# A change to a kernel

A Trainium2 kernel in raw Bass. Each change is traced through the code before it is run; then its result is given, and at the end why.

## The inputs

From the reference program:

~~~python
D_MODEL = 1024
BATCH = 1
SEQ = 1024
DEPTH = 1
DEC_BATCH = 8
DEC_SEQ = 4
PAST_LEN = 1024
PAGE_SIZE = 128
HEAD_DIM = 64
A_HEADS = 8
A_KV_HEADS = 2
A_GROUP = A_HEADS // A_KV_HEADS
IDX_HEADS = 8
IDX_DIM = 64
TOPK_MAX = 256
B_HEADS = 4
N_GROUPS = 3
DILATED_GROUPS = ((128, 1), (512, 4), (2048, 16))
MEM_TOKENS = 256
MEM_HEADS = 4
D_FF = ((8 * D_MODEL // 3 + 255) // 256) * 256
ROPE_THETA = 10000.0
RMS_EPS = 1e-6
BLOCK_Q = 128
A_Q = A_HEADS * HEAD_DIM
A_KV = A_KV_HEADS * HEAD_DIM
IDX_Q = IDX_HEADS * IDX_DIM
B_W = B_HEADS * HEAD_DIM
MEM_W = MEM_HEADS * HEAD_DIM
IN_SPLITS = (A_Q, A_KV, A_KV, IDX_Q, IDX_DIM, IDX_HEADS) + (B_W,) * (3 * N_GROUPS) + (D_MODEL, D_MODEL)
D_IN = sum(IN_SPLITS)
SPLIT_OFFSETS = tuple(int(c) for c in np.cumsum(IN_SPLITS)[:-1])
ATTN_SCALE = HEAD_DIM ** -0.5
IDX_SCALE = (IDX_HEADS * IDX_DIM) ** -0.5
kernel_name = "hybrid_dsa_dilated_gated_decoder_step"
~~~

The reference program's inputs, by name, type and shape:

~~~text
x_prompt: float32 [1, 1024, 1024]
x_sample: float32 [8, 4, 1024]
mem_prompt: float32 [1, 256, 1024]
cache_attn_kv: float32 [1, 80, 128, 2, 2, 64]
cache_idx_k: float32 [1, 80, 128, 64]
cache_win1_kv: float32 [1, 8, 128, 2, 4, 64]
cache_win2_kv: float32 [1, 8, 512, 2, 4, 64]
cache_win3_kv: float32 [1, 8, 1024, 2, 4, 64]
cache_mem_kv: float32 [1, 8, 256, 2, 4, 64]
page_table: int32 [8, 8]
g_mix: float32 [1, 1024]
w_in: float32 [1, 1024, 5704]
w_br_a: float32 [1, 512, 1024]
w_br_b: float32 [1, 256, 1024]
w_out: float32 [1, 1024, 1024]
g_mem: float32 [1, 1024]
w_mem_q: float32 [1, 1024, 256]
w_mem_kv: float32 [1, 1024, 512]
w_mem_o: float32 [1, 256, 1024]
g_ffn: float32 [1, 1024]
w_ffn_in: float32 [1, 1024, 5632]
w_ffn_out: float32 [1, 2816, 1024]
g_final: float32 [1024]
~~~

## The kernel

This version passes the check below. Parts that the changes do not touch are left out, as marked.

~~~python
import numpy as np
import concourse.bass as bass
from concourse import mybir
from contextlib import ExitStack
F32 = mybir.dt.float32
F32R = mybir.dt.float32r
I32 = mybir.dt.int32
ALU = mybir.AluOpType
ACT = mybir.ActivationFunctionType
AX = mybir.AxisListType.X
P = 128
D = 1024
# ... lines 13 to 15 left out
DB, DS = 8, 4
NS = DB * DS
# ... lines 18 to 23 left out
HD = 64
AH, AKV = 8, 2
IH = 8
BH = 4
# ... lines 28 to 42 left out
PICKED = -3.0e38
PICKED_BELOW = -2.0e38
NEG = -1.0e30
PROJ = [("qi", C_QI, 256, 4), ("qki", C_QI + 256, 328, 5), ("a0", 0, 384, 6), ("a1", 384, 384, 4)]
for _g in range(3):
    PROJ += [(f"b{_g}0", C_B + ZB * _g, 384, 6), (f"b{_g}1", C_B + ZB * _g + 384, 384, 2)]
GATES = [("gate", C_GATE + 384 * m, min(384, D_IN - C_GATE - 384 * m), 0) for m in range(6)]
COLS = PROJ + GATES
RAW = 2
NIDX = 2
STEPS = [(n, i, None) for n in range(len(PROJ)) for i in range(TILES)]
for _n in range(len(PROJ), len(COLS)):
    STEPS += [(_n, m, third) for m in range(COLS[_n][2] // P) for third in range(3)]
FIRST_STEP = [min(s for s, st in enumerate(STEPS) if st[0] == n) for n in range(len(COLS))] + [len(STEPS)]
SEL_TILES = list(range(TOPK // P, NT))
PAIRS = [(i, hp) for i in reversed(SEL_TILES) for hp in range(IH // 2)]
PAIR_AT = {FIRST_STEP[NIDX] + 1 + p: p for p in range(len(PAIRS))}
SAMPLE_FROM = FIRST_STEP[NIDX] + 2 + len(PAIRS)
PAGES_AT = {SAMPLE_FROM + 2 * b: b for b in range(DB + 1)}
SUM_AT = SAMPLE_FROM + 2 * DB + 2
EARLY = 8
GATE_FROM = FIRST_STEP[len(PROJ)]
WIN_UNITS = [(g, b) for g in range(3) for b in range(DB)]
WIN_RES = (1, DS, DS)
WIN_KEYS = (P, P, HD)
LOADS_AT = {}
for _u in range(len(WIN_UNITS)):
    LOADS_AT.setdefault(GATE_FROM + 3 * _u // 2 - 4, []).append(_u)
# ... lines 71 to 77 stand in the diff
for _i in SEL_TILES:
    SEL_OFF[_i] = _o
    _o += (_i + 1) * P
SEL_OFF["s"] = _o
NKS = PAST + NS
SEL_COLS = _o + NKS
def constants():
    c = {}
    c["ident"] = np.eye(P, dtype=np.float32)
    half = HD // 2
    inv = (10000.0 ** (-np.arange(half) / half)).astype(np.float32)
    pos = np.concatenate([np.arange(SEQ), PAST + np.tile(np.arange(DS), DB)]).astype(np.float32)
    ang = (pos[:, None] * inv[None, :]).astype(np.float32)
    cos, sin = np.cos(ang).astype(np.float32), np.sin(ang).astype(np.float32)
    rope = np.zeros((TP, 2 * HD), np.float32)
    rope[:T] = np.concatenate([cos, cos, -sin, sin], axis=1)
    c["rope"] = rope
    q, k = np.arange(P)[:, None], np.arange(P)[None, :]
    c["tri_idx"] = np.where(k <= q, 0.0, MASKED).astype(np.float32)
    cur = np.where(k <= q, 0.0, NEG)
    prev = np.where(k >= q, 0.0, NEG)
    two = np.where((k <= q) & (k // HD == q // HD), 0.0, NEG)
    c["att_mask"] = np.concatenate([prev, cur, two], axis=1).astype(np.float32)
    b, t = np.arange(NS) // DS, np.arange(NS) % DS
    c["new_idx"] = np.where((b[:, None] == b[None]) & (t[None] <= t[:, None]), 0.0, MASKED).astype(np.float32)
    r = np.arange(2 * P)
    c["row_sel"] = (r[:, None] // IH == np.arange(NS)[None]).astype(np.float32).reshape(2, P, NS).transpose(1, 0, 2).reshape(P, 2 * NS).copy()
    c["row_exp"] = (np.arange(NS)[:, None] == r[None] // IH).astype(np.float32)
    row = np.arange(P)
    c["head_mask"] = np.concatenate([(row[:, None] % AH // 4 == np.arange(AKV)[None]), (row[:, None] % BH == np.arange(BH)[None])],
                                    axis=1).astype(np.float32)
    qb, qt = row // 16, row // 4 % DS
# ... lines 110 to 117 left out
def alloc(nc, ctx):
# ... lines 119 to 123 left out
    def sem(name):
        handles.append(nc.alloc_semaphore(name))
        return handles[-1]
    ctx.callback(lambda: (nc.clear_and_free_semaphores(handles), nc.all_engine_barrier()))
    return sb, ps, sem
def project_and_select(nc, d, sel, spare):
    ctx = ExitStack()
    with ctx:
        sb, ps, sem = alloc(nc, ctx)
# ... lines 133 to 140 left out
        ident = sb("ident1", [P, P])
        rope = sb("rope", [P, TILES, 2 * HD])
        z = sb("z", [P, 3, 384])
        rot = sb("rot", [P, 2, 384])
        tri = spare
        qi_t = sb("qi_t", [P, 4, (NT - 2) * P])
        ki_t = sb("ki_t", [P, TP])
        wi = sb("wi", [P, TILES, IH])
        wi_s = sb("wi_s", [P, TILES, IH])
        relu = sb("relu", [P, 4, D])
        m8 = sb("m8", [P, 3, 8])
        pages = sb("pages", [1, DB * NPG], I32)
        new_idx = sb("new_idx", [NS, NS])
        row_sel = sb("row_sel", [P, 2, NS])
        w_rows = sb("w_rows", [P, 2])
        qis_row = sb("qis_row", [P, 2, HD])
        qis_t = sb("qis_t", [HD, 2, P])
        ki_page = gain[:, :].rearrange("p (u j e) -> p u j e", u=2, j=NPG)
        kis_t = x_in[0:HD, :, :]
        flat_relu, flat_qi, flat_rope, flat_rot = [x[:, :, :].rearrange("p a b -> p (a b)") for x in (relu, qi_t, rope, rot)]
        q_near = relu
        k_near = x_in
        k_new = relu[0:NS, 3, 0:3 * 256].rearrange("p (g c) -> p g c", g=3)
        v_new = relu[0:3 * NS, 3, 768:1024]
        q_exp = gain[:, 0:768].rearrange("p (g h e) -> p g h e", g=3, h=BH)
        q_near_t = ki_t[:, 0:768].rearrange("p (g c r) -> p g c r", g=3, c=2)
        k_new_t = ki_t[:, 768:960].rearrange("p (g c r) -> p g c r", g=3, c=2)
        q_near_row = ki_t[:, 960:1152].rearrange("p (g e) -> p g e", g=3)
        win = flat_rope[:, 0:512]
# ... lines 170 to 176 stand in the diff
        pz = ps("pz", [P, 2, 512])
        pt = ps("pt", [P, 2, 512])
        big = ps("big", [P, 2, 1024])
        s_const = sem("s_const")
        s_x = [sem(f"s_x{u}") for u in range(2)]
        s_raw = [sem(f"s_raw{u}") for u in range(RAW)]
        s_whi = sem("s_whi")
        s_wlo = sem("s_wlo")
        s_ssq = sem("s_ssq")
        s_mean = sem("s_mean")
        s_sqrt = sem("s_sqrt")
        s_dve = sem("s_dve")
        s_xn = sem("s_xn")
        s_xt = sem("s_xt")
        s_nhi = sem("s_nhi")
        s_nlo = sem("s_nlo")
        s_pad = sem("s_pad")
        s_z = sem("s_z")
        s_zev = sem("s_zev")
        s_pool = sem("s_pool")
        s_rot = sem("s_rot")
        s_store = [sem(f"s_store{u}") for u in range(3)]
        s_zt = sem("s_zt")
        s_ztev = sem("s_ztev")
        s_wi = sem("s_wi")
        s_wis = sem("s_wis")
        s_dot = sem("s_dot")
# ... lines 204 to 209 left out
        s_kptev = sem("s_kptev")
        s_sdot = sem("s_sdot")
        s_srelu = sem("s_srelu")
        s_qst = sem("s_qst")
        s_qstev = sem("s_qstev")
        s_wsel = sem("s_wsel")
        s_ssum = sem("s_ssum")
        s_snew = sem("s_snew")
        s_scs = sem("s_scs")
        s_max = sem("s_max")
        s_near = [sem(f"s_near{u}") for u in range(3)]
        s_knear = [sem(f"s_knear{u}") for u in range(2)]
        s_vnear = [sem(f"s_vnear{u}") for u in range(4)]
        s_new = sem("s_new")
        s_mul = sem("s_mul")
        s_half = sem("s_half")
        s_quart = sem("s_quart")
        s_logit = sem("s_logit")
        s_qexp = sem("s_qexp")
        s_newt = sem("s_newt")
        s_newev = sem("s_newev")
        s_newlog = sem("s_newlog")
        s_lt = sem("s_lt")
        s_soft = sem("s_soft")
        s_e = sem("s_e")
        s_diff = sem("s_diff")
        s_w = sem("s_w")
# ... lines 237 to 243 stand in the diff
            if b < 2:
                sp.wait_ge(s_xn, TILES)
            else:
                sp.wait_ge(s_kpt, b - 1)
            for j in range(NPG):
                pg = sp.value_load(pages[0:1, b * NPG + j:b * NPG + j + 1], min_val=0, max_val=d["n_phys"] - 1)
                sp.dma_start(ki_page[:, b % 2, j, :], d["cache_idx_k"][bass.ds(pg, 1), :, :].rearrange("a p e -> (a p) e")).then_inc(s_kpage[b % 2], 16)
        def unit_rows(g, b):
            c = d["cache_win"][g][b]
            if g == 0:
                return c[0:P, :].unsqueeze(1)
            v = c.rearrange("(j r) c -> j r c", r=GROUPS[g][1])
            return v[:, 0:DS, :]
        def tokens(x, k, i):
            return n_all[x][:, k * T + i * P:k * T + i * P + P]
        def w_half(n, j):
            _, c0, nc_, _ = COLS[n]
            return d["w_in"][0, 4 * P * j:4 * P * (j + 1), c0:c0 + nc_].rearrange("(k p) c -> p k c", p=P)
        def rows(i):
            return (i * P, NS if i == NT else P)
        def stores(s):
            n, i, third = STEPS[s]
            kind, c0, ncol, _ = COLS[n]
            u = s % 3
            if third is not None:
                f = c0 - C_GATE + i * P
                return [(d["gates"][f:f + P, third * THIRD:(third + 1) * THIRD], z[:, u, 0:THIRD])]
# ... lines 271 to 273 left out
            def add(dst, a, b):
                out.append((dst, z[0:r, u, a:b]))
            if kind == "qi" and samp:
                add(d["z_qi"][:, 0:256], 0, 256)
            if kind == "qki":
                add(d["new_idx_k_sample"] if samp else d["new_idx_k_prompt"][r0:r0 + r, :], 256, 320)
                if samp:
                    add(d["z_qi"][:, 256:512], 0, 256)
                    out.append((d["z_wi"], wi[0:NS, NT, :]))
# ... lines 283 to 306 left out
        for s in range(len(STEPS)):
            count[s % 3] += 16 * len(stores(s))
            stored.append(count[s % 3])
        stored_all = list(count)
        dots = [(i, 2 * hp + e) for i, hp in PAIRS for e in range(2)]
        with nc.Block() as block:
            @block.sync
            def _(sp):
# ... lines 315 to 323 left out
                def load_half(n, j):
# ... lines 325 to 328 left out
                    sp.dma_start(w_raw[:, f % RAW, :, 0:COLS[n][2]], w_half(n, j)).then_inc(s_raw[f % RAW], 16)
                def load_near(u):
                    g, b = WIN_UNITS[u]
# ... lines 332 to 337 left out
                    if u >= 3:
                        sp.wait_ge(s_logit, u - 2)
                    sp.dma_start(q_near[:, u % 3, :], d["z_qb"][g][b * DS:(b + 1) * DS, :].rearrange("t c -> (t c)").partition_broadcast(P)).then_inc(s_near[u % 3], 16)
# ... lines 341 to 343 left out
                    sp.dma_start(k_near[0:WIN_KEYS[g], u % 2, 0:WIN_RES[g] * 256].rearrange("p (r c) -> p r c", c=256),
                                 src[:, :, 0:256]).then_inc(s_knear[u % 2], 16)
                def load_new():
# ... lines 347 to 353 left out
                    for g in range(3):
# ... lines 355 to 357 left out
                        sp.dma_start(v_new[NS * g:NS * g + NS, :], new[:, 512:768]).then_inc(s_new, 16)
                def load_values(u):
                    g, b = WIN_UNITS[u]
                    if u == 2:
                        sp.wait_ge(s_mul, len(WIN_UNITS))
                    if u >= 4:
                        sp.wait_ge(s_read, u - 3)
                    src = unit_rows(g, b)
                    sp.dma_start(v_near[u % 4][0:WIN_KEYS[g], 0:WIN_RES[g] * 256].rearrange("p (r c) -> p r c", c=256),
# ... lines 367 to 394 left out
                for s in range(FIRST_STEP[NIDX], len(STEPS)):
# ... lines 396 to 401 left out
                    if s == GATE_FROM + 4:
# ... lines 403 to 406 left out
                    if n + 2 < len(COLS) and k in (3, 6):
                        load_half(n + 2, k // 3 - 1)
                for u in range(4, len(WIN_UNITS)):
# ... lines 410 to 413 left out
            def _(act):
                def split_hi(n, j):
                    f = 2 * n + j
                    w = COLS[n][2]
# ... lines 418 to 429 left out
                def hi_norm(i):
                    r0, r = rows(i)
                    act.wait_ge(s_xt, i + 1)
                    for u in range(2):
                        a = act.activation(n_hi[:, 4 * u:4 * u + 4, r0:r0 + r], big[:, i % 2, 512 * u:512 * u + 512].rearrange("p (k c) -> p k c", c=P)[:, :, 0:r], ACT.Copy)
                    a.then_inc(s_nhi, 1)
                def evac(s):
# ... lines 437 to 444 left out
                    w = COLS[n][2]
                    if COLS[n][0] == "qki":
# ... lines 447 to 464 left out
                def store(s):
# ... lines 466 to 470 left out
                    if COLS[n][0] == "qki":
# ... lines 472 to 474 left out
                def step(s):
# ... lines 476 to 479 left out
                    if n + 1 < len(COLS) and k in (min(2, last), min(5, last)):
# ... lines 481 to 505 left out
                    step(s)
                def relu_pair(p):
                    i, hp = PAIRS[p]
                    n = (i + 1) * P
                    for e in range(2):
                        j = 2 * p + e
                        act.wait_ge(s_dot, p + 1)
                        if j >= 4:
                            act.wait_ge(s_acc, j - 3)
                        act.activation(relu[:, j % 4, 0:n], big[:, e, 0:n], ACT.Relu).then_inc(s_relu, 1)
                def take_pages(b):
                    act.wait_ge(s_kpt, b + 1)
                    if b >= 2:
                        act.wait_ge(s_sdot, b - 1)
                    act.activation(kis_t[:, b % 2, :], pt[0:HD, :, :].rearrange("p a c -> p (a c)"), ACT.Copy).then_inc(s_kptev, 1)
                def take_new():
                    act.wait_ge(s_newt, 1)
                    act.activation(ki_t[:, 0:768], big[:, 0, 0:768], ACT.Copy)
                    act.activation(ki_t[:, 768:960], pt[:, 1, 0:6 * NS], ACT.Copy).then_inc(s_newev, 1)
                def exp_near():
                    act.wait_ge(s_soft, 1)
                    for g in range(3):
                        c, w = P * g, WIN_KEYS[g]
                        act.activation(probs[:, c:c + w], probs[:, c:c + w], ACT.Exp, scale=-1.0, bias=st[:, 2, g:g + 1], accum_out=st[:, 3, g:g + 1])
                        c = 384 + NS * g
                        e = act.activation(probs[:, c:c + NS], probs[:, c:c + NS], ACT.Exp, scale=-1.0, bias=st[:, 2, g:g + 1], accum_out=st[:, 4, g:g + 1])
                    e.then_inc(s_e, 1)
                    act.wait_ge(s_diff, 1)
# ... lines 534 to 542 stand in the diff
                    act.activation(srelu[:, u, 0:PAST], big[:, u, :], ACT.Relu).then_inc(s_srelu, 1)
                for s in range(FIRST_STEP[NIDX], len(STEPS)):
                    n, i, third = STEPS[s]
                    k = s - FIRST_STEP[n]
                    last = FIRST_STEP[n + 1] - FIRST_STEP[n] - 1
                    evac(s)
                    if n + 1 < len(COLS):
                        if last < 5:
                            if k == last:
                                split_hi(n + 1, 0)
                                split_hi(n + 1, 1)
                        elif k in (2, 5):
                            split_hi(n + 1, 0 if k == 2 else 1)
                    if s < FIRST_STEP[NIDX] + 2:
                        evac_t(s - 2)
                    if s in PAIR_AT:
                        relu_pair(PAIR_AT[s])
                    if s == SAMPLE_FROM - 1:
                        act.wait_ge(s_qst, 1)
                        act.activation(qis_t[:, :, :], pt[0:HD, 0, 0:2 * P].rearrange("p (a c) -> p a c", a=2), ACT.Copy).then_inc(s_qstev, 1)
                    if s in PAGES_AT:
                        b = PAGES_AT[s]
                        if b < DB:
                            take_pages(b)
                        if b in (4, 8):
                            relu_past(b // 4 - 1)
                    if s == SUM_AT - 1:
                        act.wait_ge(s_snew, 1)
                        for u in range(2):
                            a = act.activation(srelu[:, u, PAST:NKS], pt[:, 0, u * NS:(u + 1) * NS], ACT.Relu)
                        a.then_inc(s_srelu, 1)
                    if SUM_AT <= s < SUM_AT + 3:
                        c = s - SUM_AT
                        act.wait_ge(s_ssum, c + 1)
                        o = SEL_OFF["s"] + c * THIRD
                        act.activation(sel[0:NS, o:o + THIRD], pt[0:NS, 1, 0:THIRD], ACT.Copy).then_inc(s_scs, 1)
                    if s == NEW_AT:
                        take_new()
                    if s == LOGITS_AT + 1:
                        exp_near()
# ... lines 583 to 595 stand in the diff
                    f = 2 * n + j
                    w = COLS[n][2]
                    pool.wait_ge(s_whi, f + 1)
                    pool.tensor_tensor(w_lo[:, n % 2, 4 * j:4 * j + 4, 0:w], w_raw[:, f % RAW, :, 0:w],
                                       w_hi[:, n % 2, 4 * j:4 * j + 4, 0:w].bitcast(F32), ALU.subtract).then_inc(s_wlo, 1)
                done = [0]
                def rotate(s):
                    n, i, _ = STEPS[s]
                    nh = COLS[n][3]
                    u = s % 3
                    pool.wait_ge(s_zev, s + 1)
                    if s:
                        pool.wait_ge(s_rot, s)
                    zh = z[:, u, 0:nh * HD].rearrange("p (h a e) -> p h a e", h=nh, a=2)
                    a = rot[:, 0, 0:nh * HD].rearrange("p (h e) -> p h e", h=nh)
                    b = rot[:, 1, 0:nh * HD].rearrange("p (h a e) -> p h a e", h=nh, a=2)
                    cos = rope[:, i, 0:HD].unsqueeze(1).broadcast_to([P, nh, HD])
                    nsin = rope[:, i, HD:HD + 32].unsqueeze(1).broadcast_to([P, nh, 32])
                    psin = rope[:, i, HD + 32:2 * HD].unsqueeze(1).broadcast_to([P, nh, 32])
                    pool.tensor_tensor(a, z[:, u, 0:nh * HD].rearrange("p (h e) -> p h e", h=nh), cos, ALU.mult)
                    pool.tensor_tensor(b[:, :, 0, :], zh[:, :, 1, :], nsin, ALU.mult)
                    pool.tensor_tensor(b[:, :, 1, :], zh[:, :, 0, :], psin, ALU.mult).then_inc(s_pool, 1)
                    done[0] += 1
                    pool.wait_ge(s_pool, done[0])
                    add = pool.tensor_tensor(z[:, u, 0:nh * HD], rot[:, 0, 0:nh * HD], rot[:, 1, 0:nh * HD], ALU.add)
                    if COLS[n][0] == "qki":
                        add = pool.tensor_tensor(z[:, u, 320:384], rot[:, 0, 256:320], rot[:, 1, 256:320], ALU.add)
# ... lines 623 to 629 left out
                    n, i, _ = STEPS[s]
                    if i == 3:
                        split_lo(n + 1, 0)
                    if i == 6:
                        split_lo(n + 1, 1)
                    rotate(s)
                def products(u):
                    g, b = WIN_UNITS[u]
                    w, res = WIN_KEYS[g], WIN_RES[g]
                    x = q_near[0:w, u % 3, :]
                    k = k_near[0:w, u % 2, 0:res * 256].rearrange("p (t c) -> p t c", c=256)
                    pool.wait_ge(s_near[u % 3], 16 * (u // 3 + 1))
                    pool.wait_ge(s_knear[u % 2], 16 * (u // 2 + 1))
                    if g == 0:
                        k = k.broadcast_to([w, DS, 256])
                    if u:
                        pool.wait_ge(s_quart, u)
                    pool.tensor_tensor(x.rearrange("p (t c) -> p t c", c=256), k, x.rearrange("p (t c) -> p t c", c=256), ALU.mult).then_inc(s_mul, 1)
                    y = x.rearrange("p (r e) -> p r e", e=HD)
                    pool.wait_ge(s_mul, u + 1)
                    pool.tensor_tensor(y[:, :, 0:32], y[:, :, 0:32], y[:, :, 32:64], ALU.add).then_inc(s_half, 1)
                    pool.wait_ge(s_half, u + 1)
                    pool.tensor_tensor(y[:, :, 0:16], y[:, :, 0:16], y[:, :, 16:32], ALU.add).then_inc(s_quart, 1)
                u = 0
                for n in range(len(PROJ) + 1, len(COLS) + 1):
                    for j in range(2):
                        for _ in range(2):
# ... lines 657 to 662 stand in the diff
                        if u < len(WIN_UNITS):
                            products(u)
                            u += 1
            @block.vector
            def _(dve):
                own = [0]
                def chain(ins):
                    own[0] += 1
                    ins.then_inc(s_dve, 1)
                    dve.wait_ge(s_dve, own[0])
                def mean(i):
                    r0, r = rows(i)
                    dve.wait_ge(s_ssq, i + 1)
                    dve.tensor_scalar(stat[0:r, i, 2:3], stat[0:r, i, 0:1], 1.0 / D, EPS, ALU.mult, ALU.add).then_inc(s_mean, 1)
                def normed(i):
                    r0, r = rows(i)
                    dve.wait_ge(s_sqrt, i + 1)
                    chain(dve.reciprocal(stat[0:r, i, 0:1], stat[0:r, i, 1:2]))
                    dve.scalar_tensor_tensor(out=x_in[0:r, i % 2, :], in0=x_in[0:r, i % 2, :], scalar=stat[0:r, i, 0:1],
                                             in1=gain[0:r, :], op0=ALU.mult, op1=ALU.mult).then_inc(s_xn, 1)
                def lo_norm(i):
                    r0, r = rows(i)
                    dve.wait_ge(s_nhi, i + 1)
                    for u in range(2):
                        a = dve.tensor_tensor(n_lo[:, 4 * u:4 * u + 4, r0:r0 + r],
                                              big[:, i % 2, 512 * u:512 * u + 512].rearrange("p (k c) -> p k c", c=P)[:, :, 0:r],
                                              n_hi[:, 4 * u:4 * u + 4, r0:r0 + r].bitcast(F32), ALU.subtract)
                    a.then_inc(s_nlo, 1)
                dve.wait_ge(s_const, 16 * 6)
                mean(0)
                normed(0)
                mean(1)
                normed(1)
# ... lines 696 to 752 left out
                for rnd in range(ROUNDS - len(WIN_UNITS)):
                    best(("s", 3, 2), rnd)
                for u, (g, b) in enumerate(WIN_UNITS):
                    best(("s", 3, 2), ROUNDS - len(WIN_UNITS) + u)
                    w = WIN_KEYS[g]
                    dve.wait_ge(s_quart, u + 1)
                    dve.tensor_reduce(logit_t[0:w, g, b * 16:b * 16 + 16], q_near[0:w, u % 3, :].rearrange("p (r e) -> p r e", e=HD)[:, :, 0:16],
                                      AX, ALU.add).then_inc(s_logit, 1)
                    if u == 6:
                        dve.wait_ge(s_new, 16 * 11)
                        for h in range(BH):
# ... lines 764 to 766 left out
                for g in range(3):
                    c, w = P * g, WIN_KEYS[g]
# ... lines 769 to 785 left out
                for g in range(3):
                    c, w = P * g, WIN_KEYS[g]
# ... lines 788 to 792 left out
            def _(pe):
                def turn_x(i):
# ... lines 795 to 799 left out
                    for k in range(KC):
                        t = pe.transpose(big[:, i % 2, k * P:k * P + r], x_in[0:r, i % 2, k * P:(k + 1) * P], ident[0:r, 0:r])
                    t.then_inc(s_xt, 1)
                def project(s):
                    n, i, third = STEPS[s]
                    w = COLS[n][2]
# ... lines 806 to 850 left out
                def dot_pair(p):
# ... lines 852 to 856 left out
                    for c in range(0, n, 512):
                        w = min(512, n - c)
                        for e in range(2):
                            lo = e * HD
                            m = pe.matmul(big[:, e, c:c + w], qi_t[lo:lo + HD, hp, (i - 2) * P:(i - 1) * P],
# ... lines 862 to 877 left out
                def dot_pages(b):
# ... lines 879 to 882 left out
                    for e in range(2):
                        m = pe.matmul(big[r:r + 32, u, 512 * e:512 * e + 512], qis_t[:, u, r:r + 32], kis_t[:, b % 2, 512 * e:512 * e + 512],
# ... lines 885 to 900 left out
                def turn_new():
                    pe.wait_ge(s_qexp, 1)
                    pe.wait_ge(s_scs, 3)
                    for g in range(3):
                        for c in range(2):
                            k = 2 * g + c
                            pe.transpose(big[:, 0, k * P:(k + 1) * P], q_exp[:, g, 2 * c:2 * c + 2, :].rearrange("p h e -> p (h e)"), ident[:, :])
                    for g in range(3):
                        for c in range(2):
                            k = NS * (2 * g + c)
                            t = pe.transpose(pt[:, 1, k:k + NS], k_new[:, g, c * P:(c + 1) * P], ident[0:NS, 0:NS])
                    t.then_inc(s_newt, 1)
                def dot_near_new():
                    pe.wait_ge(s_newev, 1)
                    for g in range(3):
                        for c in range(2):
                            m = pe.matmul(pt[:, 0, 384 + NS * g:384 + NS * g + NS], q_near_t[:, g, c, :], k_new_t[:, g, c, :], start=(c == 0), stop=(c == 1))
                def turn_logits():
                    pe.wait_ge(s_logit, len(WIN_UNITS))
                    for g in range(3):
                        w = WIN_KEYS[g]
                        t = pe.transpose(pt[:, 0, P * g:P * g + w], logit_t[0:w, g, :], ident[0:w, 0:w])
                    t.then_inc(s_lt, 1)
                def turn_probs():
                    pe.wait_ge(s_pn, 1)
                    for g in range(4):
                        w = (P, P, HD, 3 * NS)[g]
                        t = pe.transpose(big[0:w, 0, g * P:(g + 1) * P], probs[:, g * P:g * P + w], ident[:, :])
# ... lines 929 to 945 stand in the diff
                    if s == FIRST_STEP[NIDX]:
                        turn_z(s - 1)
                    if s in PAIR_AT:
                        dot_pair(PAIR_AT[s])
                    if s == SAMPLE_FROM - 1:
                        turn_sample()
                    if s in PAGES_AT:
                        b = PAGES_AT[s]
                        if b < DB:
                            turn_pages(b)
                        if b:
                            dot_pages(b - 1)
                    if s == SUM_AT - 1:
                        dot_new()
                    if SUM_AT <= s < SUM_AT + 3:
                        sum_heads(s - SUM_AT)
                    if s == NEW_AT:
                        turn_new()
                    if s == NEW_AT + 2:
                        dot_near_new()
                    if s == LOGITS_AT:
                        turn_logits()
                    if s == PROBS_AT:
# ... lines 969 to 974 stand in the diff
PAGED = 6
OBW = 264
def has_prev(g, u):
    return (g == 0 and u > 0) or (g == 1 and u % 2 == 1)
def block_rows(ap, g, u):
    dil = GROUPS[g][1]
    v = ap[0:SEQ, :].rearrange("(j r) c -> r j c", r=dil)
    if dil == 1:
        return [(0, v[0, u * P:(u + 1) * P, :])]
    if dil == 4:
        return [(0, v[u // 2, (u % 2) * P:(u % 2 + 1) * P, :])]
    return [(0, v[2 * u, :, :]), (64, v[2 * u + 1, :, :])]
SIDE = {3 + k: ("m", k, 0) for k in range(KC)}
SIDE.update({13: ("z", 0, 0), 14: ("z", 1, 0), 16: ("t", 0, 0), 17: ("t", 1, 0), 18: ("z", 0, 1), 20: ("z", 1, 1)})
SIDE_NO = {j: n + 1 for n, j in enumerate(sorted(SIDE))}
SIDE_OF = {SIDE[j]: SIDE_NO[j] for j in SIDE}
SPLIT_FROM = 8
def attend_window(nc, d, km_t, vm):
    ctx = ExitStack()
    with ctx:
        sb, ps, sem = alloc(nc, ctx)
        ident = sb("ident2", [P, P])
        masks = sb("masks2", [P, 3 * P])
        b_row = sb("b_row", [P, BR, ZB])
        qk_t = sb("qk_t", [P, 3, 4, P])
        ob_row = sb("ob_row", [P, OR, OBW])
        probs = sb("probs", [P, 3, 1024])
        probs_t = sb("probs_t", [P, 2, 1024])
# ... lines 1003 to 1037 left out
        for j in range(NB_J):
            turns[max(0, j - 1)].append(j)
        def width(j):
            return BH * (2 * P if has_prev(*B_JOBS[j]) else P)
# ... lines 1042 to 1045 left out
        with nc.Block() as block:
# ... lines 1047 to 1069 left out
            def _(act):
# ... lines 1071 to 1075 left out
                def exp(j):
                    act.wait_ge(s_sm, j + 1)
                    u, w = j % 3, width(j) // BH
                    for h in range(BH):
# ... lines 1080 to 1082 left out
                def take_probs(j):
# ... lines 1084 to 1086 left out
                    act.activation(probs_t[:, j % 2, 0:512], p_t[:, 0, 0:512], ACT.Copy).then_inc(s_ptA, 1)
# ... lines 1088 to 1105 left out
            def _(dve):
                def soft(j):
# ... lines 1108 to 1114 left out
                    w = width(j) // BH
                    m0 = 2 * P if a == 2 else (0 if has_prev(a, b) else P)
                    for h in range(BH):
# ... lines 1118 to 1122 left out
                def take_probs(j):
# ... lines 1124 to 1129 left out
                    dve.tensor_copy(probs_t[:, j % 2, 512:w], p_t[:, 1, 0:w - 512]).then_inc(s_ptD, 1)
# ... lines 1131 to 1157 left out
            def _(pe):
# ... lines 1159 to 1165 left out
                def logits(j):
# ... lines 1167 to 1171 left out
                    for h in range(BH):
# ... lines 1173 to 1204 left out
                def values(j):
# ... lines 1206 to 1217 left out
                    for h in range(BH):
                        for n, v in enumerate(slots):
                            m = pe.matmul(p_o[:, h * HD:(h + 1) * HD], probs_t[:, j % 2, c * P:(c + 1) * P],
# ... lines 1221 to 1239 left out
def fill_aux():
# ... lines 1241 to 1244 left out
    for i in range(NT):
# ... lines 1246 to 1254 left out
        for x, job in enumerate(jobs):
            AUX[a + min(b - a - 1, x * span // len(jobs))].append(job)
    for n in range(2 * NT):
        done = UNITS_TO[n // 2] + (n % 2 + 1) * (n // 2 + 1) - 1
        AUX[done + 3].append(("t", n // 2, n % 2))
        AUX[done + 4].append(("o", n // 2, n % 2))
# ... lines 1261 to 1268 left out
def attend_sparse(nc, d, sel, oa, kv_pages, early):
    ctx = ExitStack()
    with ctx:
        sb, ps, sem = alloc(nc, ctx)
        ident = sb("ident_a", [P, P])
# ... lines 1274 to 1290 left out
        o_row = sb("o_row", [P, 2, 256])
# ... lines 1292 to 1327 left out
        with nc.Block() as block:
            @block.sync
            def _(sp):
# ... lines 1331 to 1360 left out
                sp.dma_start(early["v_new"][0:NS, :], new[:, 640:768]).then_inc(s_early, 16)
# ... lines 1362 to 1413 left out
            def _(pool):
# ... lines 1415 to 1419 left out
                def keep_window(g, b):
                    dst = d["new_win_sample"][g]
                    keep = dst.shape[1] - DS
# ... lines 1423 to 1425 left out
                pool.memset(early["v_new"][:, :], 0.0)
                pool.memset(nm_row[:, :, 0:HD], 0.0).then_inc(s_set, 1)
                pool.wait_ge(s_set, 1)
                for g in range(3):
                    keep = d["new_win_sample"][g].shape[1] - DS
                    new = d["z_b"][g][SEQ:T, :].rearrange("(b t) c -> b t c", t=DS)
                    pool.dma_start(d["new_win_sample"][g][:, keep:keep + DS, :], new[:, :, 256:768]).then_inc(s_win, 16)
# ... lines 1433 to 1439 left out
            def _(dve):
                done = [0]
                def take(t):
# ... lines 1443 to 1448 left out
                    if kind == "t":
# ... lines 1450 to 1455 left out
                        dve.tensor_tensor(o_row[:, u, :].rearrange("p (h e) -> p h e", h=4), src[:, :, 0:HD],
# ... lines 1457 to 1499 left out
            def _(pe):
                def turn(t):
# ... lines 1502 to 1530 left out
                    else:
                        pe.wait_ge(s_tD, TAKEN_D[TURN_AT[("t", i, c)]])
                        for x in range(2):
                            m = pe.transpose(p_t[:, n % 2, x * P:(x + 1) * P], o_row[:, c, x * P:(x + 1) * P], ident[:, :])
# ... lines 1535 to 1592 left out
def attend_sample_a(nc, d, sel, oa, ob, kv_pages, spare, early):
    ctx = ExitStack()
    with ctx:
        sb, ps, sem = alloc(nc, ctx)
        ident, hmask, row_exp, q_row, k_new, v_new, pages = (early[x] for x in ("ident", "hmask", "row_exp", "q_row", "k_new", "v_new", "pages"))
        cb = sb("cb", [P, 3, NT, OBW])
        low = sb("low", [P, NT, 2, BH])
        ex = sb("ex", [P, 3, NT, BH])
        tot = sb("tot", [P, 3, NT, BH])
# ... lines 1602 to 1609 left out
        probs_t = sb("probs_t3", [P, 9, P])
        st = sb("st3", [P, 2, 6])
        o_half = sb("o_half", [P, 2, 2, HD])
        o_row = sb("o_row3", [NS, 512])
# ... lines 1614 to 1639 left out
        s_ptev = sem("b_ptev")
# ... lines 1641 to 1643 left out
        s_orow = sem("b_orow")
# ... lines 1645 to 1650 left out
        def weighted(eng, g, dst, half):
            n = cb[:, g, :, 0:256].rearrange("p i (h e) -> p i h e", h=BH)
            return [eng.tensor_tensor(dst[:, i, :].rearrange("p (h e) -> p h e", h=BH), n[:, i, :, :],
                                      ex[:, g, i, :].unsqueeze(2).broadcast_to([P, BH, HD]), ALU.mult) for i in range(HALF * half, HALF * (half + 1))][-1]
        with nc.Block() as block:
            @block.sync
            def _(sp):
# ... lines 1658 to 1670 left out
                sp.dma_start(o_row[:, :], d["o_s"]).then_inc(s_orow, 16)
            @block.scalar
            def _(act):
                act.activation(ob[0][:, :, SEQ:T], spare[:, 0:2 * NS].rearrange("p (c r) -> p c r", c=2), ACT.Copy).then_inc(s_obs, 1)
# ... lines 1675 to 1686 left out
                def weights(u):
# ... lines 1688 to 1690 left out
                    for c in range(3):
                        w = min(4, 9 - 4 * c)
                        act.wait_ge(s_pt, 3 * u + c + 1)
                        act.activation(probs_t[:, 4 * c:4 * c + w, :], p_t[:, c % 2, 0:w * P].rearrange("p (a c) -> p a c", c=P),
                                       ACT.Copy).then_inc(s_ptev, 1)
# ... lines 1696 to 1725 left out
            def _(dve):
# ... lines 1727 to 1789 left out
                dve.tensor_tensor(ob[1][:, :, SEQ:T], spare[:, 0:2 * NS].rearrange("p (c r) -> p c r", c=2), ob[0][:, :, SEQ:T].bitcast(F32), ALU.subtract)
# ... lines 1791 to 1794 left out
            def _(pe):
# ... lines 1796 to 1812 left out
                def score_half(b, c):
                    u, r = b // 4, 32 * (b % 4)
                    pe.wait_ge(s_ktev, 2 * b + c + 1)
                    m = pe.matmul(p_s[r:r + 32, c, :], q_t[:, u, r:r + 32], k_t[:, b % 2, 512 * c:512 * c + 512], start=False, stop=True,
                                  skip_group_check=True)
                    if c:
                        m.then_inc(s_qk, 1)
                def bias_and_new(u):
# ... lines 1821 to 1823 left out
                    for c in range(2):
                        pe.matmul(p_s[:, c, :], row_exp[:, u, :], bias[:, 512 * c:512 * c + 512], start=True, stop=False, skip_group_check=True)
                    pe.matmul(p_n[:, 0:NS], row_exp[:, u, :], bias[:, PAST:NKS], start=True, stop=False, skip_group_check=True)
                    pe.matmul(p_n[:, 0:NS], q_t[:, u, :], k_newt[:, :], start=False, stop=True, skip_group_check=True)
                def turn_rows(i):
# ... lines 1829 to 1833 left out
                    if i >= BETWEEN:
                        pe.wait_ge(s_ptev, 3 if i < 2 * BETWEEN else 6)
# ... lines 1836 to 1838 left out
                def values(u):
                    for c in range(3):
# ... lines 1841 to 1844 left out
                        if c == 2:
                            pe.wait_ge(s_ptev, 3 * u + 1)
# ... lines 1847 to 1849 left out
                    pe.wait_ge(s_ptev, 3 * u + 3)
                    if u:
                        pe.wait_ge(s_oh, u)
                    for b in range(4):
                        r = 32 * b
                        for k in range(9):
                            v = kv_of(4 * u + b)[:, k, P:2 * P] if k < NPG else v_new[:, :]
                            m = pe.matmul(p_o[r:r + 32, 0:P], probs_t[:, k, r:r + 32], v, start=(k == 0), stop=(k == 8))
# ... lines 1858 to 1872 left out
                pe.wait_ge(s_orow, 16)
                pe.wait_ge(s_sm, 2)
                for c in range(4):
                    t = pe.transpose(p_n[:, c * NS:(c + 1) * NS], o_row[:, c * P:(c + 1) * P], ident[0:NS, 0:NS])
                t.then_inc(s_ot, 1)
class InverseRoot:
    def __init__(self, name, sem, inv, p_sum, p_inv, ones, ident, st):
        self.inv, self.p_sum, self.p_inv, self.ones, self.ident, self.st = inv, p_sum, p_inv, ones, ident, st
        self.s_sum, self.s_mean, self.s_root, self.s_col, self.s_wide, self.s_inv = (sem(f"{name}_{x}") for x in ("sum", "mn", "root", "col", "wide", "inv"))
# ... lines 1882 to 1915 left out
        sb, ps, sem = alloc(nc, ctx)
        ident = sb("ident6", [P, P])
# ... lines 1918 to 2108 left out
def attend_mem(nc, d, km_t, vm, h_t, n, inv_in, inv_out, w_first, gains):
    ctx = ExitStack()
    with ctx:
        sb, ps, sem = alloc(nc, ctx)
        ident = sb("ident7", [P, P])
# ... lines 2114 to 2120 left out
        probs_t = sb("probs_t7", [P, 2, D])
        om_row = sb("om_row", [P, 2, 256])
        top = sb("top7", [P, 2, BH])
        den = sb("den7", [P, 4, BH])
        rden = sb("rden7", [P, 2, BH])
# ... lines 2126 to 2134 left out
        sq = probs_t[:, :, :].rearrange("p a b -> p (a b)")[:, 0:T].rearrange("p (a c) -> p a c", a=3)
# ... lines 2136 to 2193 left out
        with nc.Block() as block:
# ... lines 2195 to 2213 left out
            def _(act):
# ... lines 2215 to 2244 left out
                def sample_rows():
                    act.wait_ge(s_spv, 1)
                    for c in range(2):
                        for half in range(2):
                            r = HD * half
                            e = act.activation(om[0][r:r + HD, c, SEQ:T], p_o[r:r + HD, c * P + 2 * c + half:(c + 1) * P:BH], ACT.Copy)
                    e.then_inc(s_shi, 1)
                for it in range(LAST):
                    i = it - 2
                    if 0 <= i < NT:
# ... lines 2255 to 2257 left out
                        act.activation(probs_t[:, i % 2, 0:512], p_t[:, 0, :], ACT.Copy).then_inc(s_ptA, 1)
                    i = it - 1
                    if 0 <= i < NT:
# ... lines 2261 to 2263 left out
                        for h in range(BH):
# ... lines 2265 to 2303 left out
            def _(dve):
# ... lines 2305 to 2330 left out
                for c in range(2):
                    for half in range(2):
                        r = HD * half
                        e = dve.tensor_copy(q_bd[r:r + HD, c, 2 * c + half:P:BH], qm_t[r:r + HD, c, SEQ:T])
# ... lines 2335 to 2347 left out
                def sample_low():
                    dve.wait_ge(s_shi, 1)
                    for c in range(2):
                        for half in range(2):
                            r = HD * half
                            e = dve.tensor_tensor(om[1][r:r + HD, c, SEQ:T], p_o[r:r + HD, c * P + 2 * c + half:(c + 1) * P:BH],
                                                  om[0][r:r + HD, c, SEQ:T].bitcast(F32), ALU.subtract)
                    e.then_inc(s_slo, 1)
                for it in range(LAST):
                    i = it - 3
                    if 0 <= i < NT:
# ... lines 2359 to 2363 left out
                        dve.tensor_tensor(om_row[:, i % 2, :].rearrange("p (h e) -> p h e", h=BH), p_o[:, 0:256].rearrange("p (h e) -> p h e", h=BH),
                                          den[:, i % 4, :].unsqueeze(2).broadcast_to([P, BH, HD]), ALU.mult).then_inc(s_row, 1)
                    i = it - 2
                    if 0 <= i < NT:
# ... lines 2368 to 2370 left out
                        dve.tensor_copy(probs_t[:, i % 2, 512:1024], p_t[:, 1, :]).then_inc(s_ptD, 1)
# ... lines 2372 to 2402 left out
            def _(pe):
# ... lines 2404 to 2471 left out
                for it in range(LAST):
                    i = it
                    if i < NT:
# ... lines 2475 to 2477 left out
                        for h in range(BH):
# ... lines 2479 to 2502 left out
                    if 0 <= i < NT:
# ... lines 2504 to 2509 left out
                        for h in range(BH):
                            for a in range(2):
                                m = pe.matmul(p_o[:, h * HD:(h + 1) * HD], probs_t[:, i % 2, h * 256 + a * P:h * 256 + (a + 1) * P],
# ... lines 2513 to 2589 left out
        sb, ps, sem = alloc(nc, ctx)
        ident = sb("ident8", [P, P])
# ... lines 2592 to 3067 left out
def run_phases(nc, d):
    d["g_s"] = nc.dram_tensor("g_s", (DFF, T), F32).ap()
    with ExitStack() as outer:
        def on(stack, name, shape, dt=F32, side="left"):
            return stack.enter_context(nc.sbuf_tensor(name, shape, dt, side=side))
        with ExitStack() as mixers:
            with ExitStack() as choice:
                sel = on(choice, "sel", [P, SEL_COLS], side="right")
                spare = on(choice, "spare", [P, P], side="right")
                project_and_select(nc, d, sel, spare)
# ... lines 3078 to 3083 left out
                early = {x: on(choice, f"{x}_early", shape, side="right") for x, shape in
                         (("ident", [P, P]), ("hmask", [P, AKV + BH]), ("row_exp", [NS, 2, P]), ("q_row", [P, 2, HD]), ("k_new", [NS, P]), ("v_new", [P, P]))}
# ... lines 3086 to 3088 left out
                attend_sample_a(nc, d, sel, oa, ob, kv_pages, spare, early)
# ... lines 3090 to 3103 left out
_OUTS = [("y_prompt", (1, SEQ, D)), ("y_sample", (DB, DS, D)), ("new_kv_prompt", (1, 1, SEQ, 2, AKV, HD)),
         ("new_idx_k_prompt", (1, 1, SEQ, HD)), ("new_win1_prompt", (1, 1, 128, 2, BH, HD)),
         ("new_win2_prompt", (1, 1, 512, 2, BH, HD)), ("new_win3_prompt", (1, 1, SEQ, 2, BH, HD)),
         ("new_mem_kv_prompt", (1, 1, MEMT, 2, BH, HD)), ("new_kv_sample", (1, DB, DS, 2, AKV, HD)),
         ("new_idx_k_sample", (1, DB, DS, HD)), ("new_win1_sample", (1, DB, 128, 2, BH, HD)),
         ("new_win2_sample", (1, DB, 512, 2, BH, HD)), ("new_win3_sample", (1, DB, PAST + DS, 2, BH, HD))]
def build(nc, a, o):
# ... lines 3111 to 3134 left out
    d["z_qb"] = [scratch(f"z_qb{g}", (NS, BH * HD)) for g in range(3)]
# ... lines 3136 to 3157 left out
~~~

## The check

Each version is built for the chip and then run in the instruction-level simulator with its race detector on. The run must end, and the outputs must be finite and agree with the reference within bounds. A version can fail by a data race, a semaphore race, a deadlock, NaN or inf, wrong values, a read of memory that it has not written, or a refusal by the build. The simulator fills memory that was never written with NaN and refuses most reads of bytes that still belong to an earlier tile.

## Change 1, to the kernel above

~~~diff
--- before.py
+++ after.py
@@ -71,7 +71,7 @@
 NEW_AT, LOGITS_AT, PROBS_AT = GATE_FROM + 24, GATE_FROM + 37, GATE_FROM + 40
 READ_AT = {}
 for _u in range(len(WIN_UNITS)):
-    READ_AT.setdefault(GATE_FROM + 41 + 7 * _u // len(WIN_UNITS), []).append(_u)
+    READ_AT.setdefault(GATE_FROM + 41 + 6 * _u // len(WIN_UNITS), []).append(_u)
 TURNS = [s for s in range(FIRST_STEP[NIDX]) if STEPS[s][0] or STEPS[s][1] in SEL_TILES]
 SEL_OFF = {}
 _o = 0
@@ -170,7 +170,9 @@
         probs = flat_rope[:, 512:1024]
         hmask = flat_rope[:, 1024:1024 + AKV + BH]
         st = flat_rope[:, 1032:1032 + 36].rearrange("p (a b) -> p a b", b=3)
-        probs_t = flat_rot[:, 0:512].rearrange("p (g c) -> p g c", c=P)
+        probs_new = flat_rot[0:3 * NS, 0:P]
+        spread = [flat_relu[:, 0:256], flat_relu[:, 256:1312], flat_relu[:, 1312:2368]]
+        o_row = flat_rope[:, 512:768]
         logit_t = flat_qi[:, 2048:2048 + 3 * P].rearrange("p (g c) -> p g c", c=P)
         v_near = [flat_qi[:, 0:1024], flat_qi[:, 1024:2048], x_in[:, 0, :], x_in[:, 1, :]]
         srelu = relu[:, :, :].rearrange("p a b -> p (a b)")[:, 0:2 * NKS].rearrange("p (u c) -> p u c", u=2)
@@ -237,7 +239,10 @@
         s_pn = sem("s_pn")
         s_pt = sem("s_pt")
         s_ptev = sem("s_ptev")
+        s_clear = sem("s_clear")
         s_read = sem("s_read")
+        s_orow = sem("s_orow")
+        s_ocol = sem("s_ocol")
         s_spare = sem("s_spare")
         s_rep = sem("s_rep")
         def load_pages(sp, b):
@@ -534,9 +539,17 @@
                     act.activation(st[:, 6, :], st[:, 5, :], ACT.Exp).then_inc(s_w, 1)
                 def take_probs():
                     act.wait_ge(s_pt, 1)
-                    act.activation(probs_t[:, 0:2, :], big[:, 0, 0:256].rearrange("p (g c) -> p g c", c=P), ACT.Copy)
-                    act.activation(probs_t[0:HD, 2, :], big[0:HD, 0, 256:384], ACT.Copy)
-                    act.activation(probs_t[0:3 * NS, 3, :], big[0:3 * NS, 0, 384:512], ACT.Copy).then_inc(s_ptev, 1)
+                    act.wait_ge(s_clear, 1)
+                    act.activation(probs_new, big[0:3 * NS, 0, 384:512], ACT.Copy)
+                    for half in range(2):
+                        act.activation(spread[0].rearrange("p (q x) -> p q x", q=4)[:, :, 48 * half:48 * half + 16],
+                                       big[:, 0, 0:P].rearrange("p (q x) -> p q x", q=4)[:, :, 16 * half:16 * half + 16], ACT.Copy)
+                    for g in range(1, 3):
+                        w = WIN_KEYS[g]
+                        for q in range(4):
+                            e = act.activation(spread[g][0:w, 256 * q:256 * q + 288].rearrange("p (t x) -> p t x", x=36)[:, :, 0:BH],
+                                               big[0:w, 0, g * P + 32 * q:g * P + 32 * q + 32].rearrange("p (t h) -> p t h", h=BH), ACT.Copy)
+                    e.then_inc(s_ptev, 1)
                 def relu_past(u):
                     act.wait_ge(s_sdot, 4 * u + 4)
                     act.wait_ge(s_acc, len(dots))
@@ -583,13 +596,15 @@
                     if s == PROBS_AT:
                         take_probs()
                     store(s - 2)
+                act.wait_ge(s_read, len(WIN_UNITS))
+                act.activation(o_row, big[:, 1, 0:256], ACT.Copy).then_inc(s_orow, 1)
                 for s in range(len(STEPS) - 2, len(STEPS)):
                     store(s)
-                act.wait_ge(s_read, len(WIN_UNITS))
+                act.wait_ge(s_ocol, 1)
                 for c in range(2):
                     for half in range(2):
                         r = HD * half
-                        act.activation(spare[r:r + HD, NS * c:NS * c + NS], big[r:r + HD, 1, 512 * c + 2 * c + half:512 * c + P:BH], ACT.Copy)
+                        act.activation(spare[r:r + HD, NS * c:NS * c + NS], big[r:r + HD, 0, P * c + 2 * c + half:P * (c + 1):BH], ACT.Copy)
             @block.gpsimd
             def _(pool):
                 def split_lo(n, j):
@@ -657,6 +672,9 @@
                             if u < len(WIN_UNITS):
                                 products(u)
                                 u += 1
+                        if n == len(COLS) - 1 and j == 0:
+                            pool.wait_ge(s_logit, len(WIN_UNITS))
+                            pool.memset(flat_relu[:, 0:2368], 0.0).then_inc(s_clear, 1)
                         if n < len(COLS):
                             split_lo(n, j)
                     for _ in range(2):
@@ -929,17 +947,16 @@
                     t.then_inc(s_pt, 1)
                 def read_values(u):
                     g, b = WIN_UNITS[u]
-                    w, reads = WIN_KEYS[g], DS * BH // WIN_RES[g]
+                    w = WIN_KEYS[g]
+                    row = 32 * (b // 2)
                     if u == 0:
                         pe.wait_ge(s_ptev, 1)
-                        for c in range(2):
-                            pe.matmul(big[:, 1, 512 * c:512 * c + P], v_new[:, c * P:(c + 1) * P], probs_t[0:3 * NS, 3, :], start=True, stop=False, skip_group_check=True)
+                        pe.matmul(big[:, 1, 0:256], probs_new, v_new, start=True, stop=False, skip_group_check=True)
                     pe.wait_ge(s_vnear[u % 4], 16 * (u // 4 + 1))
                     for t in range(WIN_RES[g]):
-                        col = b * DS * BH + t * BH
-                        for c in range(2):
-                            m = pe.matmul(big[:, 1, 512 * c + col:512 * c + col + reads], v_near[u % 4][0:w, t * 256 + c * P:t * 256 + (c + 1) * P],
-                                          probs_t[0:w, g, col:col + reads], start=False, stop=True, skip_group_check=True)
+                        x = 32 * (b * WIN_RES[g] + t)
+                        m = pe.matmul(big[row:row + 32, 1, 0:256], spread[g][0:w, x:x + 32], v_near[u % 4][0:w, t * 256:(t + 1) * 256],
+                                      start=False, stop=True, skip_group_check=True)
                     m.then_inc(s_read, 1)
                 for s in range(FIRST_STEP[NIDX], len(STEPS)):
                     project(s)
@@ -969,6 +986,10 @@
                         turn_probs()
                     for u in READ_AT.get(s, []):
                         read_values(u)
+                pe.wait_ge(s_orow, 1)
+                for c in range(2):
+                    t = pe.transpose(big[:, 0, c * P:(c + 1) * P], o_row[:, c * P:(c + 1) * P], ident[:, :])
+                t.then_inc(s_ocol, 1)
 B_JOBS = [(g, u) for g in range(3) for u in range(NT)]
 NB_J = len(B_JOBS)
 BR, OR = 16, 5
~~~

### Trace

1. The hunks in order.
- `READ_AT`: the step factor goes from 7 to 6.
- Views: `probs_t` goes. In come `probs_new` (`flat_rot`, 96 rows, columns 0:128), `spread` (`flat_relu` 0:256, 256:1312, 1312:2368) and `o_row` (`flat_rope` 512:768, the bytes of `probs`).
- Semaphores: `s_clear`, `s_orow`, `s_ocol` are new.
- `take_probs`: one new wait, then copies from `big` row 0 into the new views.
- ACT tail: `s_read` is awaited before the last two stores, `o_row` is filled, and after `s_ocol` `spare` is filled from `big[:, 0]`.
- Pool: a wait on `s_logit` and a memset of `flat_relu` 0:2368.
- `read_values`: output rows become queries, in `big[:, 1, 0:256]`.
- PE tail: two transposes into `big[:, 0, 0:256]`.

2. Step numbers. PROJ has 10 entries and GATES has 6. Gates 10 to 14 are 384 wide, giving 9 steps each. `NEW_AT`, `LOGITS_AT` and `PROBS_AT` are GATE_FROM+24, +37 and +40. The final gate takes what is left of the columns; with two D_MODEL gates, 2048-1920 = 128, so 3 steps, +45 to +47. `READ_AT` gives u=0..3 at +41, u=12 at 41+3 = +44, and u=20..23 at 41+5 = +46. All lie inside the loop, so all 24 reads are issued.

3. Does the spread layout place each probability in the right column? Group 0: b=0 goes to 0:16, b=1 to 48:64, b=7 (q=3, half=1) to 192+48 = 240:256. The reader takes `x = 32*b`: b=1 reads 32:64, with data at offset 16, and writes at row 0, so rows 16:32. b=7 reads 224:256, with data at offset 16, at row 96, so rows 112:128. Both equal 16b.

4. Groups 1 and 2: copy q writes at 256q+36t', where t' runs 0..7 and is 4*(b%2)+t. The reader uses x = 32*(4b+t) = 256*(b//2)+32t'. The offset in the block is 4t'. For b=0,t=0 it is 0. For b=3,t=2, q=1 and t'=6: write 256+216 = 472, block 448:480, offset 24, row 32, output rows 56:60, and 16*3+4*2 = 56. For b=7,t=3: write 768+252 = 1020:1024, block 992:1024, offset 28, row 96+28 = 124. No entry crosses its block. The q=3 view ends at 1056, exactly the slice width, and 1312+1056 = 2368 is the memset end. Source columns `g*P + 32*q` with (t h) agree with query order b,t,h.

5. Are the gaps zero rather than stale products? The memset covers all partitions and all 2368 columns. ACT copies only after `act.wait_ge(s_clear, 1)`. Since PE waits on `s_ptev`, incremented by the last ACT copy, it sees both.

6. Who still owns `flat_relu` 0:2368 at the memset? `q_near` slots 0, 1 and part of 2. Pool's own wait on `s_near` orders every load. DVE's reduces each increment `s_logit`, and the memset waits for 24, so the last reader is done. Pool's earlier adds were consumed by DVE after `s_quart`, so its own writes are complete too; the skill's caution about Q7 cores needs no more here. `k_new` and `v_new` start at 3072 and 3840, beyond the memset. The `srelu` readers precede the first `q_near` loads; those gating lines are left out but are not changed.

7. Can the memset stall the machine? Pool takes 6 products per n: n=11..14 gives 24, so at n=15, j=0 all products have been issued. `s_logit` 24 needs only DVE's rounds, `s_quart`, and at u=6 `s_new`. Pool already issued `split_lo(14, *)`, on which the SP reloads of raw halves and PE's gate 14 depend. PE itself waits for `s_logit` 24 at +37, before gate 15 needs `split_lo(15, *)`. ACT reaches `s_clear` at +40, having done `split_hi(15, 0)` at +38; `split_hi(15, 1)` follows at +41, and Pool wants it only after the memset. No circle.

8. PE's first read: `pe.matmul(big[:, 1, 0:256], probs_new, v_new, start=True...)`. K=96, M=128, N=256, one bank (1 KiB of 2 KiB). Contracting over 96 new keys gives query rows by 256 value columns. It sets has-written bits for four quadrants and 256 columns. Every later matmul writes 32 rows at 0, 32, 64 or 96 over the same 256 columns with `start=False`, so it adds. The PSUM page's rule about different row tiles asks where the operands start: all start at partition 0, only the column tile varies, and MATMULs finish in order. K is 128 or 64 with `spread` and `v_near` both cut at `0:w`. M=32 outputs at 32-row offsets are legal.

9. Slots: `v_near[u % 4]` waits on `16 * (u // 4 + 1)`: u=0 16, u=13 64, u=23 96. Reload of u waits on `s_read` u-3: u=4 waits for 1. The first read needing a reload is still at +42, as before. Group 0 reads 256 columns and groups 1 and 2 read t*256 up to 1024, as loaded.

10. ACT tail. Could awaiting `s_read` 24 before the last stores lock? The reads end at +46 on PE; PE's last project needs evacuations that ACT has done inside the loop. The stores left are of steps +46 and +47, whose z slots nobody reuses. SP's value loads wait on `s_read` in the printed part, and lines 410 to 413 are left out. Nothing printed makes a read depend on those stores.

11. `o_row` over `probs`: the last reader of `probs` is `turn_probs`, whose `s_pt` ACT awaited in `take_probs`. `st` starts at 1032 and `hmask` at 1024, clear of 512:768. The source bank big[1] low is finished by `s_read`. Reading PSUM from ACT with fp32 is legal.

12. PE tail: transposes write `big[:, 0, 0:256]` after `s_orow`; ACT's own reads of that bank in `take_probs` precede it on ACT's strict FIFO. ACT reads back after `s_ocol`. No other engine is in that bank. Transposed row = value column, column = query. `P * c + 2 * c + half` to `P * (c + 1)` by 4 gives 32 items for starts 0..3: head 2c+half, rows 64*half, order b*4+t, matching `spare[r:r + HD, NS * c:...]`. The block end orders `spare` for later phases.

13. Remaining names: `probs_new` uses `rot` after the rotations ended with PROJ, bytes formerly inside `probs_t`. No SBUF is added. Each new semaphore has one increment and one threshold, so no alternate meeting exists. All printed uses of `probs_t` in this phase were replaced.

14. Weighing: layout, accumulation bits, waits and banks all close. The riskiest access is the memset over the `q_near` bytes, closed by `pool.wait_ge(s_logit, len(WIN_UNITS))`, followed by ACT's wait on `s_clear`. The remaining doubt lies in the omitted SP lines. The forecast is that the version passes.

Verdict before the run: it passes the check (chance of passing: 86 in 100).

### Result

The version passed the check. It also gave the right result on a Trainium2 chip.

## Why change 1 passed

A near version deadlocked:

~~~text
DeadlockException: Deadlock detected!
simulate(): machine quiescent with 53 timeline(s) still parked — deadlock:
  core 0 I-1203: parked on SemWait { wait: SyncWait { sync_type: semaphore, id: 172, ant_name: Some("s_read"), wait_mode: sem_ge_imm, wait_value: Some(1), wait_reg: None }, receive_overhead_ns: 0 }
  core 0 I-2318: parked on SemWait { wait: SyncWait { sync_type: semaphore, id: 171, ant_name: Some("s_clear"), wait_mode: sem_ge_imm, wait_value: Some(1), wait_reg: None }, receive_overhead_ns: 8 }
[cut]
~~~

From that version to this one:

~~~diff
--- before.py
+++ after.py
@@ -673,4 +673,7 @@
                                 products(u)
                                 u += 1
+                        if n == len(COLS) - 1 and j == 0:
+                            pool.wait_ge(s_logit, len(WIN_UNITS))
+                            pool.memset(flat_relu[:, 0:2368], 0.0).then_inc(s_clear, 1)
                         if n < len(COLS):
                             split_lo(n, j)
@@ -679,6 +682,4 @@
                             products(u)
                             u += 1
-                pool.wait_ge(s_logit, len(WIN_UNITS))
-                pool.memset(flat_relu[:, 0:2368], 0.0).then_inc(s_clear, 1)
             @block.vector
             def _(dve):
~~~

The easiest place to break is the order in which Pool clears `flat_relu` relative to the weight splits of the last gate. ACT reaches `take_probs` at `PROBS_AT`, GATE_FROM+40, and stops at `act.wait_ge(s_clear, 1)`. Gate 14 starts at GATE_FROM+36, so ACT issues `split_hi(15, 0)` at +38 (k=2) but `split_hi(15, 1)` only at +41 (k=5).

In the near version the memset came after the whole Pool loop, hence after `split_lo(15, 1)`. That call waits with `pool.wait_ge(s_whi, f + 1)`, f=31, for the split ACT would issue at +41. ACT waits for Pool and Pool for ACT. In the message, I-2318 is parked on `s_clear` 1, which only `take_probs` awaits. I-1203, on `s_read` 1, is likely SP's `load_values(4)`, starved because no `read_values` ran. Pool's own wait is cut from the message and follows from the code.

Here `if n == len(COLS) - 1 and j == 0:` puts the clear before both splits of gate 15. All 24 products are issued by then (six for each n from 11 to 14), so `s_logit` can reach 24 without either split. The deciding rule, that an engine passes its own waits in program order and none may depend on a later step of the waiting engine, comes from the code and the message.

The trace in hindsight. The forecast was right. Step 7 decided it: `split_hi(15, 0)` at +38, `s_clear` at +40, `split_hi(15, 1)` at +41, with Pool needing the last "only after the memset". The near run is exactly the reverse order. Recounted and correct: reads at +41 to +46, the spread offsets 24 and 28, thresholds 64 and 96, the `flat_relu` bounds. Step 6 rested on left-out lines for the `srelu` readers, and step 10 for the SP lines. The result settles both doubts for the simulator, and the chip run gave the right values.

To carry over. When a clear and its semaphore are added to a queue that also consumes another engine's staged output, list by step number what that engine issues before and after its wait on the clear; the clear must not stand behind anything it issues after.
